# A change to a kernel

A Trainium2 kernel in Tile. Each change is traced through the code before it is run; then its result is given, and at the end why.

## The inputs

From the reference program:

~~~python
D_MODEL = 1024
BATCH = 1
SEQ = 512
DEPTH = 2
N_A = DEPTH // 2
N_B = DEPTH - N_A
N_VRES = max(N_A - 1, 0)
HEAD_DIM = 64
N_HEADS = D_MODEL // HEAD_DIM
D_FF = 4 * D_MODEL
DECAY_LORA = 64
AAA_LORA = 64
MV_LORA = 32
GATE_LORA = 160
Q_BLOCK = 128
N_MOD = 6
NORM_EPS = 1e-6
GN_EPS = 64e-5
L2_EPS = 1e-12
DEPTH_2 = 1
DN_HEADS = 8
DN_HEAD_DIM = 128
DN_WIDTH = DN_HEADS * DN_HEAD_DIM
CONV_K = 5
CHUNK = 64
MLA_HEADS = 8
Q_LORA = 512
KV_LORA = 256
NOPE_DIM = 128
ROPE_DIM = 64
V_DIM = 128
QK_DIM = NOPE_DIM + ROPE_DIM
MLA_WIDTH = MLA_HEADS * V_DIM
ROPE_THETA = 10000.0
N_EXPERTS = 16
CAPACITY_FACTOR = 2
D_EXPERT = 1024
N_BRANCHES = 2
EPS = 1e-6
IN_SPLITS = (3 * DN_WIDTH,
             DN_WIDTH,
             2 * DN_HEADS,
             2 * DN_HEADS,
             Q_LORA,
             KV_LORA,
             ROPE_DIM,
             N_BRANCHES * D_MODEL)
N_IN = sum(IN_SPLITS)
_drawn_inputs = setup_inputs
def setup_inputs(seed=0):
    out = dict(first_inputs(seed))
    for name, value in second_inputs(seed + 1).items():
        if name != "x":
            out[name + "_2"] = value
    return out
def setup_inputs(seed=0):
    import zlib
    import numpy as np
    out = dict(_drawn_inputs(seed))
    spreads = {}
    factors = {'rw_w1': 8.0,
     'rw_w2': 8.0,
     'rw_kk': 5.01,
     'rw_ka': 4.448,
     'rw_lnw': 4.926,
     'rw_lnb': 8.0,
     'kv_norm_g': 8.0,
     'kv_mod_b': 8.0,
     'kv_kg': 8.0,
     'fx_qg': 8.0,
     'final_g': 2.766,
     'b_mod_2': 3.941,
     'g_mix_2': 5.59,
     'a_log_2': 2.767,
     'dn_o_gain_2': 7.481,
     'q_gain_2': 8.0,
     'w_uq_2': 4.487,
     'kv_gain_2': 8.0,
     'g_ffn_2': 4.936}
    for name, (base, spread) in spreads.items():
        noise = np.random.default_rng([zlib.crc32(name.encode()), seed]).standard_normal(out[name].shape)
        drawn = base * np.exp(spread * noise) if base else spread * noise
        out[name] = __import__('jax').numpy.asarray(drawn.astype(out[name].dtype))
    for name, factor in factors.items():
        out[name] = (out[name] * factor).astype(out[name].dtype)
    return out
~~~

## The kernel

This version passes the check below. Parts that the changes do not touch are left out, as marked.

~~~python
import contextlib
import itertools
import numpy as _np
import concourse.bass as bass
import concourse.bacc as _bacc
import concourse.tile as _tile
from concourse import mybir
from concourse.bass_utils import run_bass_kernel_spmd as _run
F32 = mybir.dt.float32
F32R = mybir.dt.float32r
I32 = mybir.dt.int32
AF = mybir.ActivationFunctionType
OP = mybir.AluOpType
# ... lines 14 to 16 left out
D = 1024
# ... lines 18 to 21 left out
NG = 12
EPS = 1e-6
PL = 2
C1 = 3
BY = 50
SK = (0, 0)
SR = (0, 0)
SP0 = (2, 2)
SP1 = (0, 0)
SC = (0, 0)
SM = ((1, 1, 1, 1), (1, 1, 1, 1))
# ... lines 33 to 39 stand in the diff
    c["ident"] = _np.eye(128)
    c["ones"] = _np.ones((128, 128))
    s, t = (i % 64)[:, None], _np.arange(64)[None, :]
    c["gmask"] = _np.concatenate([s < t, s <= t], 1)
    s1 = _np.tile((_np.arange(512) % 64 != 0)[None], (128, 1))
    bo = _np.zeros((128, 8, 16))
    for p in range(8):
        bo[:64, p, 2 * p] = 1
        bo[64:, p, 2 * p + 1] = 1
    c["bo16"] = bo.reshape(128, 128)
    s2 = _np.concatenate([_np.zeros((128, 384)), _np.where(i[None, :] <= i[:, None], 0.0, -1e30)], 1)
# ... lines 51 to 55 left out
    c["gt"] = i[:, None] > i[None, :]
# ... lines 57 to 76 left out
_COLS = [
    ("c", 8), ("c_2", 8), ("mod_b", 96), ("norm_mix_g", 16), ("norm_mlp_g", 16),
# ... lines 79 to 84 left out
_HEADS = [("kv_kg", 64, 2), ("fx_qg", 64, 2), ("kv_fb", 16, 1)]
# ... lines 86 to 98 left out
class K:
    def __init__(self, tc, nc, A, coff, poff):
        self.tc, self.nc, self.A = tc, nc, A
# ... lines 102 to 104 left out
    def nm(self, s="t"):
        self.n += 1
        return f"{s}{self.n}"
    def s(self, dt=F32, shape=None):
        if self.fs:
            return self.fp.tile([128, 512], dt, name=self.nm("f"), tag="f")
        return self.sp.tile([128, 512] if shape is None else shape, dt, name=self.nm("s"), tag="s")
    def ps(self):
        return self.bank("f" if self.fb else "b")
# ... lines 114 to 120 left out
    def col(self, name, i=0, n=1):
        o = self.poff[name] + i
        return self.P[:, o:o + n]
    def open_weights(self, wel=2048):
        self.wel = wel
        self.wcm = self.tc.tile_pool(name=self.nm("wp"), bufs=2, side="right", reuse_waits="tile")
        self.wp = self.wcm.__enter__()
    def close_weights(self):
        self.wcm.__exit__(None, None, None)
    def wsplit(self, src, shape, lo_eng=None):
# ... lines 131 to 133 left out
        lo = self.wp.tile(shape, F32R, name=self.nm("wl"), tag="wl")
# ... lines 135 to 137 left out
        (lo_eng or nc.vector).tensor_tensor(lo, raw, hi.bitcast(F32), op=OP.subtract)
        return hi, lo
    def split(self, src, hi=None, lo=None, lo_eng=None):
        nc = self.nc
        hi = hi or self.s(F32R)
        lo = lo or self.s(F32R)
        nc.scalar.activation(hi, src, AF.Copy)
        (lo_eng or nc.vector).tensor_tensor(lo, src, hi.bitcast(F32), op=OP.subtract)
        return hi, lo
    def dense_fm(self, W, h, n0, n1, use, kt0=0):
        self.dense_cols(W, h, [[(c, min(128, n1 - c))] for c in range(n0, n1, 128)], use, kt0)
    def dense_cols(self, W, h, tiles, use, kt0=0):
# ... lines 150 to 152 left out
        for m0 in range(0, len(tiles), per):
# ... lines 154 to 163 left out
            hi, lo = self.wsplit([(slice(a, a + w), W[kt0 * 128:(kt0 + nk) * 128, c:c + w].rearrange("(k p) n -> p k n", p=128))
# ... lines 165 to 176 left out
    def dense_tmc(self, W, h, blocks, use):
# ... lines 178 to 180 left out
        for cb, runs in enumerate(blocks):
            pts = [self.ps() for _ in range(4)]
            ks = self.wel // 512
            for k0 in range(0, nk, ks):
# ... lines 185 to 189 left out
                hi, lo = self.wsplit(src, [128, kn, w])
# ... lines 191 to 228 left out
    def mod_gen(self, jobs):
        nc = self.nc
        steps = [(job, hb, kh, j) for job in jobs for hb in range(2) for kh in range(2) for j in (0, 2)]
        def load(i):
            (_, W, v, _, _), hb, kh, j = steps[i]
            raw = self.mq.tile([128, 2, 512], F32, name=self.nm("mr"), tag="mr", bufs=4)
            r0, c0 = kh * 512 + j * 128, v * 1024 + hb * 512
            nc.sync.dma_start(raw, W[r0:r0 + 256, c0:c0 + 512].rearrange("(k p) n -> p k n", p=128))
            return raw
        held = [load(i) for i in range(3)]
        for i, ((cn, W, v, bias, out), hb, kh, j) in enumerate(steps):
            if i + 3 < len(steps):
                held.append(load(i + 3))
            raw = held.pop(0)
            if kh + j == 0:
                pt = self.bank("m")
                if hb == 0:
                    tp = self.mq.tile([128, 32, 32], F32, name=self.nm("mt"), tag="mt", bufs=1)
            for d in range(2):
                q = slice(32 * (j + d), 32 * (j + d) + 32)
                nc.tensor.matmul(pt[q], self.crep[cn][:, kh * 4 + j + d, :], raw[:, d],
                                 start=(kh == 0), stop=(kh == 1), skip_group_check=True)
            if kh and j:
                nc.vector.transpose(tp[:, hb * 16:hb * 16 + 16, :].rearrange("p a b -> p (a b)"), pt)
                if hb:
                    po = self.bank("m")
                    nc.tensor.matmul(po[:, :32], self.cst("modsel"), tp[:, :, 0], start=True, stop=True)
                    for a in range(4):
                        q = slice(32 * a, 32 * a + 32)
                        nc.vector.tensor_tensor(out[q], po[q, a:32:4], bias[q], op=OP.add)
            yield
    def mod_vgen(self, jobs):
        nc = self.nc
        steps = [(job, hb, k) for job in jobs for hb in range(2) for k in range(0, 8, 2)]
        def load(i):
            (_, W, v, _, _), hb, k = steps[i]
            raw = self.mq.tile([128, 2, 512], F32, name=self.nm("mr"), tag="mr", bufs=4)
            c0 = v * 1024 + hb * 512
            nc.sync.dma_start(raw, W[k * 128:k * 128 + 256, c0:c0 + 512].rearrange("(k p) n -> p k n", p=128))
            return raw
        held = [load(i) for i in range(3)]
        for i, ((cn, W, v, bias, out), hb, k) in enumerate(steps):
            if i + 3 < len(steps):
                held.append(load(i + 3))
            raw = held.pop(0)
            if hb + k == 0:
                acc = self.mq.tile([128, 2, 512], F32, name=self.nm("mt"), tag="mt", bufs=1)
            for d in range(2):
                c = self.crep[cn][:, k + d, 0:1]
                if k + d == 0:
                    nc.vector.tensor_scalar(acc[:, hb], raw[:, d], c, None, op0=OP.mult)
                else:
                    nc.vector.scalar_tensor_tensor(acc[:, hb], raw[:, d], c, acc[:, hb], op0=OP.mult, op1=OP.add)
            if hb and k == 6:
                pt = self.bank("m")
                a3 = acc.rearrange("p h (m i) -> p (h m) i", i=128)
                for j in range(4):
                    q = slice(32 * j, 32 * j + 32)
                    nc.tensor.matmul(pt[q, 0:256], self.cst("ones")[:, 0:32], a3[:, :, q], start=True, stop=True,
                                     skip_group_check=True)
                nc.vector.transpose(acc[:, 0, 0:256], pt[:, 0:256])
                nc.vector.tensor_tensor(out, acc[:, 0, 0:256:32], bias, op=OP.add)
            yield
    def sumsq(self, xT, gain=None):
# ... lines 293 to 303 left out
        pt = self.ps()
# ... lines 305 to 307 left out
    def rstd_fm(self, xT, n=D):
        nc = self.nc
        pt = self.sumsq(xT)
        ln = self.s()
        nc.scalar.activation(ln, pt, AF.Ln, scale=1.0 / n, bias=self.cst("eps")[:, 0:1])
        r = self.s()
        nc.scalar.activation(r, ln, AF.Exp, scale=-0.5)
# ... lines 315 to 320 left out
        nc.scalar.activation(l1, p1, AF.Ln, scale=1.0 / D, bias=e)
        nc.scalar.activation(v, l1, AF.Exp, scale=-1.0)
        nc.vector.tensor_tensor(v, p2, v, op=OP.mult)
        nc.scalar.activation(l2, v, AF.Ln, scale=1.0 / D, bias=e)
        nc.vector.tensor_tensor(l2, l2, l1, op=OP.add)
        nc.scalar.activation(l2, l2, AF.Exp, scale=-0.5)
        nc.scalar.activation(l1, l1, AF.Exp, scale=-0.5)
        return l1, l2
    def norm_mod(self, xT, rstd, G, sh, new=None):
# ... lines 330 to 345 left out
    def rwkv(self, x_dram, G, sh, gt, xT):
        nc, tc, A = self.nc, self.tc, self.A
# ... lines 348 to 415 left out
        V = [[None, None] for _ in range(4)]
# ... lines 417 to 425 left out
        kT, CA = [], []
# ... lines 427 to 447 left out
        spr = self.spread(rinv[0:16], 16, 64)
# ... lines 449 to 451 left out
        def use_r(p, pt):
# ... lines 453 to 457 left out
            W = self.wp.tile([128, 8, 65], F32, name=self.nm("W"), tag="w65")
# ... lines 459 to 475 left out
            for tt in range(4):
                nc.tensor.matmul(pbon[:, tt * 16 + 2 * p:tt * 16 + 2 * p + 2], prod[:, tt * 128:tt * 128 + 128],
                                 self.cst("bo2"), start=(p == 0 and tt == 0), stop=(p == 7 and tt == 3),
                                 skip_group_check=True)
# ... lines 480 to 494 left out
        idn = self.cst("ident")
        Y = [[None, None] for tt in range(4)]
        with tc.tile_pool(name="rwb", bufs=2, side="right", reuse_waits="tile") as bp:
# ... lines 498 to 505 left out
            X, BKt, GB = [None, None], [None, None], [None, None]
            def prepare(hf):
# ... lines 508 to 511 left out
                for p in range(8):
# ... lines 513 to 516 left out
                    for hd in range(2):
                        q = slice(hd * 64, hd * 64 + 64)
                        for ci in range(4):
                            cs = slice(ci * 128, ci * 128 + 128)
                            nc.tensor.matmul(pts[hd][:, cs], bk[q, cs], ar[q, cs], start=(ci == 0), stop=(ci == 3),
                                             skip_group_check=True)
# ... lines 523 to 544 left out
                    dg = self.s()
# ... lines 546 to 548 left out
                    else:
                        for ci in range(4):
                            nc.scalar.activation(dg[:, ci * 128:ci * 128 + 128], idn, AF.Copy,
                                                 scale=WCp[:, p, hf * 4 + ci:hf * 4 + ci + 1])
# ... lines 553 to 600 left out
            def finish(tt, g):
                y = Y[tt][g]
                y3 = y.rearrange("p (h v) -> p h v", v=64)
                st = self.mp.tile([128, 8], F32, name=self.nm("st"), tag="st8", bufs=4)
                nc.vector.tensor_reduce(st, y3, axis=AX.X, op=OP.add)
                nc.vector.tensor_scalar(st, st, -1.0 / 64, None, op0=OP.mult)
                (nc.gpsimd if tt > 1 else nc.vector).tensor_tensor(y3, y3, st.unsqueeze(2).to_broadcast([128, 8, 64]), op=OP.add)
                sq = self.s()
                nc.scalar.activation(sq, y, AF.Square)
                nc.vector.tensor_reduce(var[:, tt, g], sq.rearrange("p (h v) -> p h v", v=64), axis=AX.X, op=OP.add)
                if tt < 2:
                    Y[tt][g] = self.keep(y)
# ... lines 613 to 616 left out
            SV = [new_sv(0), new_sv(1)]
# ... lines 618 to 622 left out
            for c in range(8):
# ... lines 624 to 659 left out
                if c < 7:
                    for g in range(2):
# ... lines 662 to 667 left out
                        last = nc.vector.tensor_tensor(SV[c + 1][g][0:64], pn[0:64], z[g][oq[g]], op=OP.add)
# ... lines 669 to 681 left out
        gt = gt()
        self.open_weights()
        g2 = self.wp.tile([128, 2, D], F32, name=self.nm("lw"), tag="wr")
        nc.sync.dma_start(g2[:, 0], A["rw_g2"][0:128])
        nc.sync.dma_start(g2[0:32, 1], A["rw_g2"][128:160])
        nc.scalar.activation(var, var, AF.Ln, scale=1.0 / 64, bias=self.cst("eps")[:, 1:2])
        nc.scalar.activation(var, var, AF.Exp, scale=-0.5)
        for tt in range(4):
            for g in range(2):
# ... lines 691 to 694 left out
                V[tt][g] = self.fetch(V[tt][g])
                v3 = V[tt][g].rearrange("p (h v) -> p h v", v=64)
                nc.gpsimd.tensor_tensor(v3, v3, bonus[:, tt, 8 * g:8 * g + 8].unsqueeze(2).to_broadcast([128, 8, 64]), op=OP.mult)
        z = []
        idn = self.cst("ident")
        for p in range(8):
            g, o = p // 4, (p % 4) * 128
            pa, pb, pg = self.ps(), self.ps(), self.ps()
            for tt in range(4):
                nc.tensor.transpose(pa[:, tt * 128:tt * 128 + 128], Y[tt][g][:, o:o + 128], idn)
                nc.tensor.transpose(pb[:, tt * 128:tt * 128 + 128], V[tt][g][:, o:o + 128], idn)
            fs = slice(p * 128, p * 128 + 128)
# ... lines 707 to 709 left out
            nc.scalar.activation(t, pa, AF.Identity, scale=self.col("rw_lnw", p), bias=self.col("rw_lnb", p))
            t2 = self.s()
            nc.vector.tensor_tensor(t2, pb, t, op=OP.add)
            t3 = self.s()
            nc.vector.tensor_tensor(t3, pg, t2, op=OP.mult)
            z.append(self.split(t3, lo_eng=nc.gpsimd))
# ... lines 716 to 720 left out
        def use_o(m, pt):
            nc.vector.scalar_tensor_tensor(xo[m], pt, gt[:, m:m + 1], xo[m], op0=OP.mult, op1=OP.add)
        self.dense_fm(A["rw_wo"], z, 0, D, use_o)
        return xo
    def mlp(self, xT, G, sh, gt, up, down, sp):
        nc = self.nc
        rstd = self.rstd_fm(xT)
        h = self.norm_mod(xT, rstd, G, sh)
        for q in range(4):
            u = []
            def use_u(m, pt):
# ... lines 732 to 735 left out
                u.append(self.split(sq))
                self.spare(sp[m % 2])
            self.dense_fm(up, h, q * 1024, q * 1024 + 1024, use_u)
            def use_d(m, pt):
                nc.vector.scalar_tensor_tensor(xT[m], pt, gt[:, m:m + 1], xT[m], op0=OP.mult, op1=OP.add)
                self.spare(sp[2 + m % 2])
            self.dense_fm(down, u, 0, D, use_d, kt0=q * 8)
        return xT
    def head_rms(self, pss, n=64):
        nc = self.nc
        r = self.s()
        nc.scalar.activation(r[0:16], pss[0:16], AF.Ln, scale=1.0 / n, bias=self.cst("eps")[0:16, 0:1])
        nc.scalar.activation(r[0:16], r[0:16], AF.Exp, scale=-0.5)
        return self.spread(r[0:16], 16, 64)
    def attend(self, units, score, finish, ahead=2):
        held = [score(u) for u in units[:ahead]]
        for i, u in enumerate(units):
            if i + ahead < len(units):
                held.append(score(units[i + ahead]))
            finish(u, *held[i])
            held[i] = None
    def dg(self):
# ... lines 758 to 763 stand in the diff
        def take(dst, pss):
            def use(p, pt):
                o = self.s()
                nc.scalar.activation(o, pt, AF.Copy)
                sq = self.s()
                nc.scalar.activation(sq, pt, AF.Square)
                nc.tensor.matmul(pss[0:16], self.cst("bo16")[:, p * 16:p * 16 + 16], sq, start=(p == 0), stop=(p == 7))
                dst.append(o)
            return use
        f = self.s()
        F = self.s()
        def use_f(m, pt):
            q = slice(0, 16)
            nc.vector.tensor_scalar(f[q], pt[q], self.col("kv_fb")[q], None, op0=OP.add)
            e = self.s()
            nc.vector.scalar_tensor_tensor(e[q], f[q], -1.0, f[q], op0=OP.mult, op1=OP.max)
            nc.scalar.activation(e[q], e[q], AF.Exp, scale=-1.0)
            nc.scalar.activation(e[q], e[q], AF.Ln, bias=1.0)
            nc.vector.scalar_tensor_tensor(f[q], f[q], 0.0, e[q], op0=OP.min, op1=OP.subtract)
            on = self.s()
# ... lines 784 to 806 stand in the diff
        qT, pss = [], self.ps()
        self.dense_fm(wqg, h, 0, D, take(qT, pss))
# ... lines 809 to 883 stand in the diff
        for k in range(KT):
            self.nc.sync.dma_start(d[k * 128:k * 128 + 128], xT[k])
        return d
    def keep(self, t, dt=F32):
        d = self.dp.tile([128, 512], dt, name=self.nm("kd"))
        self.nc.scalar.dma_start(d, t)
        return d
    def fetch(self, d, dt=F32, q=slice(0, 128)):
        t = self.s(dt)
        self.nc.sync.dma_start(t[q], d[q])
        return t
    @contextlib.contextmanager
    def behind(self, by=1000000, slots=True):
        tc = self.tc
        p, fs, fb = tc.cur_priority, self.fs, self.fb
        tc.cur_priority = p + by
        self.fs, self.fb = slots, True
        yield
        self.fs, self.fb = fs, fb
        tc.cur_priority = p
# ... lines 904 to 906 left out
    def dense_gen(self, chunks, ps, los):
        nc = self.nc
        def prepare(i):
# ... lines 910 to 918 left out
            return self.wsplit([(slice(a, a + w), W[kt0 * 128:(kt0 + nk) * 128, c:c + w].rearrange("(k p) n -> p k n", p=128))
                                for a, c, w in runs], [128, nk, o], los[i % len(los)])
        nxt = prepare(0)
        for i, (W, kt0, nk, tiles, h, use, tm) in enumerate(chunks):
            hi, lo = nxt
            h = h() if callable(h) else h
            if tm:
                wd = sum(w for _, w in tiles[0])
                outs = [(hi, lo, [(a[:, tt * 128:tt * 128 + 128], b[:, tt * 128:tt * 128 + 128]) for a, b in h], tt, 128, wd) for tt in range(4)]
            else:
                outs, o = [], 0
                for j, t in enumerate(tiles):
                    w = sum(w for _, w in t)
                    outs.append((hi[:, :, o:o + w], lo[:, :, o:o + w], h, j, w, 512))
                    o += w
            for n, (wh, wl, hh, j, rows, cols) in enumerate(outs):
                pt = ps()
                for k in range(nk):
                    a, b = hh[k]
                    tri = [(wh[:, k], a), (wl[:, k], a), (wh[:, k], b)]
                    for q, (x, y) in enumerate(tri):
# ... lines 940 to 950 left out
    def dn_gates(self, pt):
        nc, A = self.nc, self.A
# ... lines 953 to 957 left out
        nc.scalar.activation(rep[:, 0], rep[:, 0], AF.Exp)
        t = self.s()
        nc.vector.tensor_copy(t[0:32], pt[0:32])
        pt = self.ps()
        for tt in range(4):
# ... lines 963 to 968 left out
        nc.scalar.activation(e, e, AF.Exp, scale=-1.0)
# ... lines 970 to 994 left out
    def tri_inverse2(self, bp, UB):
# ... lines 996 to 1045 left out
        idn = self.cst("ident")
# ... lines 1047 to 1071 left out
    def dn_conv(self, m, pt):
# ... lines 1073 to 1075 left out
        nc.scalar.activation(y, pt, AF.Identity, scale=cw(2))
# ... lines 1077 to 1079 left out
        th = self.s()
        nc.scalar.activation(th, y, AF.Tanh, scale=0.5)
        nc.vector.scalar_tensor_tensor(y, th, 1.0, y, op0=OP.add, op1=OP.mult)
        return y
    def dn_group(self, bp, tiles, gi, gs, Zs, out):
        nc = self.nc
        idn = self.cst("ident")
        tl = tiles()
        qk, vT = tl[:8], tl[8:]
# ... lines 1089 to 1093 left out
        V, KTk = [], []
# ... lines 1095 to 1106 left out
        spr = self.spread(r[0:8], 8, 128)
        yield 3.0
        for i in (4, 0, 5, 1, 6, 2, 7, 3):
            rB = spr(i)
            nc.vector.tensor_tensor(qk[i], qk[i], rB, op=OP.mult)
            yield 0.3
        qT, kT = qk[0:4], qk[4:8]
# ... lines 1114 to 1158 left out
        col = lambda t, c, d, i: t[:, c, d * 8 + 4 * gi + i:d * 8 + 4 * gi + i + 1]
        for st in range(4):
# ... lines 1161 to 1221 left out
        st = self.mp.tile([128, 4, 4], F32, name=self.nm("so"), tag="so", bufs=2)
        rs = self.mp.tile([128, 4, 4], F32, name=self.nm("so"), tag="so", bufs=2)
        for tt in range(4):
# ... lines 1225 to 1227 left out
        nc.scalar.activation(rs, st, AF.Ln, scale=1.0 / 128, bias=self.cst("eps")[:, 0:1])
        nc.scalar.activation(rs, rs, AF.Exp, scale=-0.5)
        hg = self.mp.tile([128, 1], F32, name="hg", bufs=1)
        nc.vector.tensor_scalar(hg, self.col("dn_o_gain_2"), 0.5, None, op0=OP.mult)
        for tt in range(4):
# ... lines 1233 to 1243 left out
    def mixer(self, H, bpm, fpm):
        nc, tc, A = self.nc, self.tc, self.A
# ... lines 1246 to 1248 left out
        gpm = tc.tile_pool(name="gp", bufs=NG, side="right", reuse_waits="tile")
        self.gp = gpm.__enter__()
        W = A["w_in_2"]
# ... lines 1252 to 1284 left out
        self.open_psum(b=8)
# ... lines 1286 to 1337 left out
    def mla_gen(self, cks, H, out):
        nc, A = self.nc, self.A
        raw, nq, nk = [], [], []
        kr, tb, acc = [None], [None], [None]
        new = lambda dt=F32: self.gp.tile([128, 512], dt, name=self.nm("g"), tag="g")
        def use_c(m, pt):
# ... lines 1344 to 1347 left out
            i, n, dst, gain = (m, 2, nk, "kv_gain_2") if m < 2 else (m - 3, 4, nq, "q_gain_2")
# ... lines 1349 to 1366 left out
        Qd, Kt, V = [None] * 12, [], [[None] * 4 for _ in range(2)]
# ... lines 1368 to 1391 left out
        qt = [[(i * 192, 128)] for i in range(8)] + [[(p * 384 + 128, 64), (p * 384 + 320, 64)] for p in range(4)]
# ... lines 1393 to 1398 left out
        idn = self.cst("ident")
        QK, QR = {}, {}
# ... lines 1401 to 1406 left out
        def score(u):
            h, qt = u
# ... lines 1409 to 1415 left out
            pS = self.ps()
            nc.tensor.matmul(pS, qs[:, dq], ks, start=True, stop=False)
            nc.tensor.matmul(pS, QR[h // 2][q, dq], kr[0][q], start=False, stop=True)
            st = self.mp.tile([128, 4], F32, name=self.nm("st"), tag="st", bufs=8)
            nc.vector.tensor_reduce(st[:, 0:1], pS, axis=AX.X, op=OP.max, negate=True)
            L = self.s()
            nc.scalar.activation(L, pS, AF.Exp, bias=st[:, 0:1], accum_out=st[:, 1:2])
            nc.vector.reciprocal(st[:, 2:3], st[:, 1:2])
            dg = self.dg()
# ... lines 1425 to 1430 left out
        po = [None]
        def finish(u, L, dg):
            h, qt = u
            dq = slice(qt * 128, qt * 128 + 128)
            if qt == 0:
                po[0] = self.bank("m")
            pt = self.ps()
            for sb in range(4):
                ss = slice(sb * 128, sb * 128 + 128)
                nc.tensor.matmul(pt[:, ss], L[:, ss], dg, start=(sb == 0), stop=True, skip_group_check=True)
            t = self.s()
            if qt % 2:
                nc.scalar.activation(t, pt, AF.Copy)
            else:
                nc.vector.tensor_copy(t, pt)
            o = (h % 4) * 128
            for sb in range(4):
                nc.tensor.matmul(po[0][:, dq], V[h // 4][sb][:, o:o + 128], t[:, sb * 128:sb * 128 + 128],
                                 start=(sb == 0 and qt == 0), stop=(sb == 3), skip_group_check=True)
            if qt == 3:
                t = self.s()
                nc.scalar.activation(t, po[0], AF.Copy)
                out.append(self.keep(t))
# ... lines 1454 to 1470 left out
    def route(self, h):
        nc, A = self.nc, self.A
        idn = self.cst("ident")
# ... lines 1474 to 1481 left out
        st = self.mp.tile([128, 4, 2], F32, name="rst", bufs=1)
# ... lines 1483 to 1491 left out
        for tt in range(4):
# ... lines 1493 to 1500 left out
        on = self.s()
# ... lines 1502 to 1506 left out
        for tt in range(4):
# ... lines 1508 to 1511 left out
    def experts(self, h, ring):
        nc, A = self.nc, self.A
        idn = self.cst("ident")
        ht = []
        for tt in range(4):
            row = []
            for b in range(2):
# ... lines 1519 to 1521 left out
                hi, lo = self.s(F32R), self.s(F32R)
# ... lines 1523 to 1531 left out
        def gather(g):
# ... lines 1533 to 1537 left out
            for f in range(8):
                pt = self.ps()
                for tt in range(4):
                    hi, lo = ht[tt][f // 4]
# ... lines 1542 to 1546 left out
        gate = self.mp.tile([128, 8], F32, name="gate", bufs=1)
        def slots(g):
            pg = self.ps()
            for j in range(4):
# ... lines 1551 to 1556 left out
                for tt in range(4):
                    nc.tensor.transpose(pt[:, tt * 128:tt * 128 + 128], OH[g][tt][:, cs].bitcast(F32), idn)
                OT[pr] = self.s(F32R)
                nc.scalar.activation(OT[pr], pt, AF.Copy)
            nc.vector.tensor_copy(gate[0:64, 4 * g:4 * g + 4], pg[0:64, 8 * g:8 * g + 64:18])
            nc.vector.tensor_copy(gate[64:128, 4 * g:4 * g + 4], pg[64:128, 8 * g + 1:8 * g + 64:18])
# ... lines 1563 to 1565 left out
        for pr in range(8):
            g, co = pr // 4, (pr % 4) * 128
            G = [self.ps() for _ in range(2)]
            U = [self.ps() for _ in range(2)]
            for W, B in ((A["w_gate_2"], G), (A["w_up_2"], U)):
                for k0 in range(0, 8, 2):
                    for e in range(2):
                        w = ring()
                        nc.sync.dma_start(w, W[2 * pr + e, k0 * 128:k0 * 128 + 256].rearrange("(k p) n -> p k n", p=128))
                        q = slice(64 * e, 64 * e + 64)
                        for k in range(2):
                            for n in range(2):
                                nc.tensor.matmul(B[n][q], XE[g][k0 + k][:, co + 64 * e:co + 64 * e + 64], w[:, k, n * 512:n * 512 + 512],
                                                 start=(k0 + k == 0), stop=(k0 + k == 7), skip_group_check=True)
            if pr in (0, 2):
                slots(pr // 2)
            if pr == 1:
                gather(1)
                del ht
            HT = []
            for n in range(2):
                sg = self.s()
                nc.scalar.activation(sg, G[n], AF.Silu)
                hd = self.s()
                nc.vector.tensor_tensor(hd, U[n], sg, op=OP.mult)
                pt = self.ps()
                for j in range(4):
                    nc.tensor.transpose(pt[:, j * 128:j * 128 + 128], hd[:, j * 128:j * 128 + 128], idn)
# ... lines 1594 to 1597 left out
            for k0 in range(0, 8, 2):
                for e in range(2):
                    w = ring()
                    nc.sync.dma_start(w, A["w_down_2"][2 * pr + e, k0 * 128:k0 * 128 + 256].rearrange("(k p) n -> p k n", p=128))
                    q = slice(64 * e, 64 * e + 64)
                    for k in range(2):
                        kk = k0 + k
                        for n in range(2):
                            nc.tensor.matmul(Yp[n][q], HT[kk // 4][:, (kk % 4) * 128 + 64 * e:(kk % 4) * 128 + 64 * e + 64],
                                             w[:, k, n * 512:n * 512 + 512], start=(kk == 0), stop=(kk == 7), skip_group_check=True)
            for n in range(2):
                hi, lo = self.s(F32R), self.s(F32R)
                nc.scalar.activation(hi, Yp[n], AF.Copy, scale=gate[:, pr:pr + 1])
                nc.vector.scalar_tensor_tensor(lo, Yp[n], gate[:, pr:pr + 1], hi.bitcast(F32), op0=OP.mult, op1=OP.subtract)
                for j in range(4):
                    m = n * 4 + j
                    js = slice(j * 128, j * 128 + 128)
                    pt = self.ps()
                    nc.tensor.matmul(pt, hi[:, js], OT[pr], start=True, stop=False)
                    nc.tensor.matmul(pt, lo[:, js], OT[pr], start=False, stop=True)
# ... lines 1618 to 1622 left out
        return acc
    def begin(self, st, slots=66):
        tc, nc = self.tc, self.nc
        self.cp = st.enter_context(tc.tile_pool(name="cp", bufs=1))
        nC = sum(w for _, w in self.coff.values())
        self.C = self.cp.tile([128, nC], F32, name="C")
        nc.scalar.dma_start(self.C, self.A["C"])
        nP = sum(n for _, n in _COLS) + len(_HEADS)
        self.P = self.cp.tile([128, nP], F32, name="P")
        nc.scalar.dma_start(self.P, self.A["P"])
# ... lines 1633 to 1641 stand in the diff
        self.pp = self.ppm.__enter__()
    def close_psum(self):
        self.ppm.__exit__(None, None, None)
    def bank(self, tag):
        return self.pp.tile([128, 512], F32, name=self.nm("ps" + tag), tag=tag, bufs=self.pb[tag])
    def open_slots(self, slots):
        self.scm = self.tc.tile_pool(name=self.nm("sp"), bufs=slots, reuse_waits="tile")
        self.sp = self.scm.__enter__()
    def close_slots(self):
        self.scm.__exit__(None, None, None)
    def gain(self, g, sc):
        t = self.cp.tile([128, 8], F32, name=self.nm("gain"))
        self.nc.vector.scalar_tensor_tensor(t, sc, 1.0, g, op0=OP.add, op1=OP.mult)
        return t
    def affine(self, v, a, b):
        t = self.cp.tile([128, 8], F32, name=self.nm("aff"))
        self.nc.vector.tensor_scalar(t, v, a, b, op0=OP.mult, op1=OP.add)
        return t
    def mods(self, cn, W, b, vs, M):
        return [(cn, W, v, self.col(b[0], b[1] + v * 8, 8), M[:, v]) for v in vs]
    def spare(self, n):
        traced = self.nc.cur_bb.bb.instructions
        eng = mybir.EngineType.PE if self.done < 32 else PIN
        last = next(i for i in reversed(traced) if i.engine == eng)
        with self.behind(BY, slots=False), self.tc.issue_after(last):
            for _ in range(n):
                self.done += 1
                next(self.rest, None)
    def need(self, n):
        self.spare(max(0, 8 * n - self.done))
    def program(self, out):
        tc, nc, A, col = self.tc, self.nc, self.A, self.col
        with contextlib.ExitStack() as st:
            self.begin(st, 59)
            self.mod_setup()
            M0, M1, M2 = (self.cp.tile([128, 6, 8], F32, name=n) for n in ("M0", "M1", "M2"))
            MK = self.cp.tile([128, 2, 8], F32, name="MK")
            m0, m1, m2 = ("mod_b", 0), ("mod_b", 48), ("b_mod_2", 0)
            xT = self.load_x(A["xT"])
            self.run(self.mod_gen(self.mods("c", A["mod_w"][0], m0, (1, 0), M0)))
# ... lines 1682 to 1699 stand in the diff
            self.close_weights()
            self.mqm.__exit__(None, None, None)
            self.close_psum()
            self.open_psum(b=4, f=3, m=1)
            fpm = tc.tile_pool(name="fp", bufs=NF, side="right", reuse_waits="tile")
            self.fp = fpm.__enter__()
            self.open_weights(1024)
            bpm = tc.tile_pool(name="dnp", bufs=1, side="right", reuse_waits="tile")
            G = self.gain(col("g_mix_2", 0, 8), M2[:, 1])
            nc.vector.tensor_tensor(G, G, col("final_g", 0, 8), op=OP.mult)
            r1, r2 = self.rstd_twice(xT, col("final_g", 0, 8))
            h = self.norm_mod(xT, r2, G, M2[:, 0], lambda: self.fp.tile([128, 512], F32R, name=self.nm("f"), tag="f"))
            for k in range(KT):
                nc.vector.scalar_tensor_tensor(xT[k], xT[k], col("final_g", k), r1, op0=OP.mult, op1=OP.mult)
            xd = self.spill(xT)
            del xT, r1, r2
            H = [h]
            del h
            merged = self.mixer(H, bpm, fpm)
            left = tc.tile_pool(name="ringl", bufs=1, reuse_waits="tile")
            rl = left.__enter__()
            lr = lambda: rl.tile([128, 2, 1024], F32, name=self.nm("rg"), tag="rg", bufs=5)
            mh = [self.split(t, lo_eng=nc.gpsimd) for t in merged]
            xT = self.load_x(xd)
            gt = self.affine(M2[:, 2], 0.5, 0.0)
            def use_o(m, pt):
                nc.vector.scalar_tensor_tensor(xT[m], pt, gt[:, m:m + 1], xT[m], op0=OP.mult, op1=OP.add)
            self.dense_fm(A["w_out_2"], mh, 0, D, use_o)
            del mh
            self.close_weights()
            right = tc.tile_pool(name="ringr", bufs=1, side="right", reuse_waits="tile")
            rr = right.__enter__()
# ... lines 1732 to 1737 left out
            G = self.gain(col("g_ffn_2", 0, 8), M2[:, 4])
            rstd = self.rstd_fm(xT)
            h = []
            for k in range(KT):
                t = self.s()
                nc.vector.scalar_tensor_tensor(t, xT[k], G[:, k:k + 1], rstd, op0=OP.mult, op1=OP.mult)
                nc.scalar.activation(t, t, AF.Identity, bias=M2[:, 3, k:k + 1])
                h.append(t)
            xd = self.spill(xT)
            del xT
            acc = self.experts(h, ring)
            xT = self.load_x(xd)
            for k in range(KT):
                nc.vector.scalar_tensor_tensor(xT[k], acc[k], M2[:, 5, k:k + 1], xT[k], op0=OP.mult, op1=OP.add)
# ... lines 1752 to 1754 left out
            right.__exit__(None, None, None)
            left.__exit__(None, None, None)
            self.close_slots()
            self.close_psum()
    def load_x(self, ap):
        out = []
        for k in range(KT):
            x = self.s()
            self.nc.sync.dma_start(x, ap[k * 128:k * 128 + 128])
            out.append(x)
        return out
_DEV = [
    ("mod_w", "mod_w", None), ("kv_mod_w", "kv_mod_w", None), ("mlp_up", "mlp_up", None), ("mlp_down", "mlp_down", None),
    ("kv_w", "kv_w", None), ("pos", "positions_2", None),
    ("a_log_2", "a_log_2", "row"), ("dt_bias_2", "dt_bias_2", "row"),
] + [(n, n, 0) for n in (
    "rw_wr", "rw_wk", "rw_wv", "rw_wo", "rw_w1", "rw_w2", "rw_a1", "rw_a2", "rw_g1", "rw_g2", "fx_wqg", "fx_wo", "w_mod_2",
    "w_in_2", "w_uq_2", "w_ukv_2", "w_o_dn_2", "w_o_mla_2", "w_out_2", "w_router_2", "w_gate_2", "w_up_2", "w_down_2")]
def kernel(**inputs):
# ... lines 1774 to 1782 left out
    A, feed = {}, {}
    for n, a in arrays.items():
        nm = f"in_{n}_dram"
        A[n] = nc.dram_tensor(nm, a.shape, mybir.dt.from_np(a.dtype), kind="ExternalInput").ap()
# ... lines 1787 to 1793 left out
~~~

## The check

Each version is built for the chip and then run in the instruction-level simulator with its race detector on. The run must end, and the outputs must be finite and agree with the reference within bounds. A version can fail by a data race, a semaphore race, a deadlock, NaN or inf, wrong values, a read of memory that it has not written, or a refusal by the build. The simulator fills memory that was never written with NaN and refuses most reads of bytes that still belong to an earlier tile. Tile gives a tile its slot at its first write; tiles of one tag take their slots in the order in which the code first writes them, while other ready work may be reordered; a deadlock over slots is found when the kernel is built.

## Change 1, to the kernel above

~~~diff
--- before.py
+++ after.py
@@ -33,7 +33,11 @@
 PIN = mybir.EngineType.DVE
 SI = 16
 S_T = 0
-SF = (0, 0)
+BG = 50
+QB = 2
+PQ = 0
+GQ = (0, 1)
+AH = 2
 def _consts():
     c = {}
     i = _np.arange(128)
@@ -758,6 +762,13 @@
         return self.mp.tile([128, 128], F32, name=self.nm("dg"), tag="dg", bufs=4)
     def fox(self, xT, Gkv, shkv, G, sh, gt):
         nc, tc, A = self.nc, self.tc, self.A
+        self.close_weights()
+        self.mqm.__exit__(None, None, None)
+        self.close_psum()
+        self.open_psum(b=6, f=2)
+        vpm = tc.tile_pool(name="vp", bufs=1, side="right", reuse_waits="tile")
+        vp = vpm.__enter__()
+        self.open_weights(1024)
         rstd = self.rstd_fm(xT)
         h = self.norm_mod(xT, rstd, Gkv, shkv)
         kv_w, wqg = A["kv_w"], A["fx_wqg"]
@@ -784,23 +795,26 @@
             nc.vector.memset(on[q], 1.0)
             nc.vector.tensor_tensor_scan(F[q], on[q], f[q], 0.0, op0=OP.mult, op1=OP.add)
         self.dense_fm(kv_w, h, 2 * D, 2 * D + 16, use_f)
-        qd = self.dp.tile([16, 2, 512], F32, name="qd")
-        kd = self.dp.tile([16, 2, 512], F32, name="kd")
+        qd = self.dp.tile([16, 4, 512], F32, name="qd")
+        kd = self.dp.tile([16, 4, 512], F32, name="kd")
         on = self.s()
         nc.gpsimd.memset(on[0:16], 1.0)
-        nF = self.s()
-        nc.vector.tensor_scalar(nF[0:16], F[0:16], -1.0, None, op0=OP.mult)
-        nc.sync.dma_start(qd[:, 0, :], F[0:16])
-        nc.sync.dma_start(qd[:, 1, :], on[0:16])
-        nc.sync.dma_start(kd[:, 0, :], on[0:16])
-        nc.sync.dma_start(kd[:, 1, :], nF[0:16])
+        Fp = self.split(F)
+        for i, part in enumerate(Fp):
+            part = part[0:16].bitcast(F32)
+            nF = self.s()
+            nc.vector.tensor_scalar(nF[0:16], part, -1.0, None, op0=OP.mult)
+            for d, t, n in ((qd, part, i), (qd, on[0:16], 2 + i), (kd, on[0:16], i), (kd, nF[0:16], 2 + i)):
+                nc.sync.dma_start(d[:, n, :], t)
         kT, pss = [], self.ps()
         self.dense_fm(kv_w, h, 0, D, take(kT, pss))
         kr = self.head_rms(pss)
         V = [[None, None] for _ in range(4)]
         def use_v(cb, tt, pt):
-            V[tt][cb] = self.s()
-            nc.scalar.activation(V[tt][cb], pt, AF.Copy)
+            t = vp.tile([128, 4, 3, 64], F32, name=self.nm("V"), tag="v", bufs=8)
+            nc.gpsimd.memset(t[:, :, 1, :], 2.0)
+            nc.scalar.activation(t[:, :, 0:3:2, :], pt.rearrange("p (j b f) -> p j b f", b=2, f=64), AF.Copy)
+            V[tt][cb] = t.rearrange("p j b f -> p (j b f)")
         self.dense_tm(kv_w, h, D, 2 * D, use_v)
         h = self.norm_mod(xT, rstd, G, sh)
         cmask = self.mask(1)
@@ -809,75 +823,106 @@
         qg = self.mp.tile([128, 1], F32, name="qg")
         nc.vector.tensor_scalar(qg, self.col("fx_qg"), 0.125, None, op0=OP.mult)
         qr = self.head_rms(pss)
+        xd = self.spill(xT)
+        del xT
         th = []
         def use_g(m, pt):
             t = self.s()
             nc.scalar.activation(t, pt, AF.Tanh, scale=0.5)
             th.append(t)
-        self.dense_fm(wqg, h, D, 2 * D, use_g)
-        del h
         z = []
         idn = self.cst("ident")
-        po = {}
-        QA, KA = {}, {}
-        def prep(p):
-            for X, xT, spr, gain, ext in ((QA, qT, qr, qg, qd), (KA, kT, kr, self.col("kv_kg"), kd)):
-                rB = spr(p)
-                for hd in range(2):
-                    q = slice(hd * 64, hd * 64 + 64)
+        po, zz, QK = {}, {}, {}
+        qk = lambda n: vp.tile([128, 512], F32R, name=self.nm("qk"), tag=n, bufs=QB)
+        def gate(p):
+            with self.behind(BG, slots=False):
+                self.dense_fm(wqg, h, D + p * 128, D + p * 128 + 128, use_g)
+        t2 = [None, None]
+        def prep(hh):
+            p, hd = hh // 2, hh % 2
+            if hd == 0:
+                for k, (xT, spr, gain) in enumerate(((qT, qr, qg), (kT, kr, self.col("kv_kg")))):
                     t = self.s()
-                    nc.vector.scalar_tensor_tensor(t[0:64], xT[p][q], gain[q], rB[q], op0=OP.mult, op1=OP.mult)
-                    nc.sync.dma_start(t[64:66], ext[2 * p + hd])
-                    X[2 * p + hd] = t
+                    nc.vector.scalar_tensor_tensor(t, xT[p], gain, spr(p), op0=OP.mult, op1=OP.mult)
+                    xT[p] = None
+                    t2[k] = t
+            tq, tk = t2
+            lo, up = slice(0, 64), slice(64, 128)
+            q = (lo, up)[hd]
+            a, b, c, d = (qk(n) for n in "abcd")
+            nc.scalar.activation(a[lo], tq[q], AF.Copy)
+            nc.scalar.activation(c[lo], tk[q], AF.Copy)
+            nc.scalar.activation(b[up], tq[q], AF.Copy)
+            nc.scalar.activation(d[lo], tk[q], AF.Copy)
+            nc.sync.dma_start(a[64:68].bitcast(F32), qd[2 * p + hd])
+            nc.sync.dma_start(c[64:68].bitcast(F32), kd[2 * p + hd])
+            nc.gpsimd.tensor_tensor(b[lo], tq[q], (b if hd else a)[q].bitcast(F32), op=OP.subtract)
+            (nc.vector if hd else nc.gpsimd).tensor_tensor(d[up], tk[q], c[lo].bitcast(F32), op=OP.subtract)
+            QK[2 * p + hd] = a, b, c, d
+        gate(0)
         prep(0)
         def score(u):
             p, hd, qt = u
             hh = 2 * p + hd
-            if (hd, qt) == (0, 1) and p < 7:
-                prep(p + 1)
+            if qt == PQ and hh < 15:
+                prep(hh + 1)
+            if (hd, qt) == GQ and p < 7:
+                gate(p + 1)
             N = qt * 128 + 128
+            Np = max(N, 256)
+            a, b, c, d = QK[hh]
             pS = self.ps()
-            nc.tensor.matmul(pS[:, :N], QA[hh][0:66, N - 128:N], KA[hh][0:66, :N], start=True, stop=True)
-            b = cmask[:, 512 - N:]
+            nc.tensor.matmul(pS[:, :Np], a[0:68, N - 128:N], c[0:68, :Np], start=True, stop=False)
+            nc.tensor.matmul(pS[:, :Np], b[:, N - 128:N], d[:, :Np], start=False, stop=True)
+            if qt == 3:
+                QK[hh] = None
             st = self.mp.tile([128, 4], F32, name=self.nm("st"), tag="st", bufs=8)
             L = self.s()
-            nc.vector.tensor_tensor_reduce(L[:, :N], pS[:, :N], b, -1.0, 3e38, OP.add, OP.min, st[:, 0:1])
-            nc.scalar.activation(L[:, :N], L[:, :N], AF.Exp, scale=-1.0, bias=st[:, 0:1], accum_out=st[:, 1:2])
-            nc.vector.reciprocal(st[:, 2:3], st[:, 1:2])
-            dg = self.dg()
-            nc.gpsimd.tensor_scalar(dg, idn, st[:, 2:3], 0.5, op0=OP.mult, op1=OP.mult)
-            return L, dg
-        def finish(u, L, dg):
+            nc.vector.tensor_tensor_reduce(L[:, :N], pS[:, :N], cmask[:, 512 - N:], -1.0, 3e38, OP.add, OP.min, st[:, 0:1])
+            nc.scalar.activation(L[:, :N], L[:, :N], AF.Exp, scale=-1.0, bias=st[:, 0:1])
+            return L,
+        def finish(u, L):
             p, hd, qt = u
             hh = 2 * p + hd
             q = slice(hd * 64, hd * 64 + 64)
-            if (hd, qt) == (0, 0):
-                po[p] = self.ps()
+            if qt == 0:
+                po[hh] = self.ps()
             N = qt * 128 + 128
             pt = self.ps()
             for sb in range(qt + 1):
                 ss = slice(sb * 128, sb * 128 + 128)
-                nc.tensor.matmul(pt[:, ss], L[:, ss], dg, start=(sb == 0), stop=True, skip_group_check=True)
+                nc.tensor.transpose(pt[:, ss], L[:, ss], idn)
             t = self.s()
             if qt % 2:
                 nc.scalar.activation(t[:, :N], pt[:, :N], AF.Copy)
             else:
                 nc.vector.tensor_copy(t[:, :N], pt[:, :N])
-            vs = slice((hh % 8) * 64, (hh % 8) * 64 + 64)
+            o = (p % 4) * 192 + hd * 64
             for sb in range(qt + 1):
-                nc.tensor.matmul(po[p][q, qt * 128:N], V[sb][hh // 8][:, vs], t[:, sb * 128:sb * 128 + 128],
+                nc.tensor.matmul(po[hh][:, qt * 128:N], V[sb][hh // 8][:, o:o + 128], t[:, sb * 128:sb * 128 + 128],
                                  start=(sb == 0 and qt == 0), stop=(sb == qt), skip_group_check=True)
-            self.spare(SF[qt % 2])
-            if (hd, qt) == (1, 3):
-                zz = self.s()
-                nc.vector.scalar_tensor_tensor(zz, th[p], 1.0, po[p], op0=OP.add, op1=OP.mult)
-                z.append(self.split(zz, lo_eng=nc.gpsimd))
-        self.attend([(p, hd, qt) for p in range(8) for hd in range(2) for qt in range(4)], score, finish)
+            if qt == 3:
+                if hd == 0:
+                    zz[p] = self.s()
+                r = self.s()
+                nc.vector.reciprocal(r[q], po[hh][64 - hd * 64:128 - hd * 64])
+                nc.vector.scalar_tensor_tensor(zz[p][q], th[p][q], 1.0, po[hh][q], op0=OP.add, op1=OP.mult)
+                nc.gpsimd.tensor_tensor(zz[p][q], zz[p][q], r[q], op=OP.mult)
+                if hd:
+                    z.append(self.split(zz[p], lo_eng=nc.gpsimd))
+                    zz[p] = th[p] = None
+        self.attend([(p, hd, qt) for p in range(8) for hd in range(2) for qt in range(4)], score, finish, AH)
+        del h
+        xT = self.load_x(xd)
         def use_o(m, pt):
             nc.vector.scalar_tensor_tensor(xT[m], pt, gt[:, m:m + 1], xT[m], op0=OP.mult, op1=OP.add)
-        self.need(9)
-        gt = gt()
         self.dense_fm(A["fx_wo"], z, 0, D, use_o)
+        self.close_weights()
+        vpm.__exit__(None, None, None)
+        self.close_psum()
+        self.open_psum(b=5, f=2, m=1)
+        self.open_mq()
+        self.open_weights()
         return xT
     def spill(self, xT):
         d = self.dp.tile([D, 512], F32, name=self.nm("xd"))
@@ -1633,9 +1678,11 @@
         self.mp = st.enter_context(tc.tile_pool(name="mp", bufs=2))
         self.dp = st.enter_context(tc.tile_pool(name="dp", bufs=1, space=DRAM))
         self.open_psum(b=5, f=2, m=1)
-        self.mqm = tc.tile_pool(name="mq", bufs=1, side="right", reuse_waits="tile")
+        self.open_mq()
+        self.open_slots(slots)
+    def open_mq(self):
+        self.mqm = self.tc.tile_pool(name=self.nm("mq"), bufs=1, side="right", reuse_waits="tile")
         self.mq = self.mqm.__enter__()
-        self.open_slots(slots)
     def open_psum(self, **bufs):
         self.pb = bufs
         self.ppm = self.tc.tile_pool(name=self.nm("pp"), bufs=1, space=PSUM, reuse_waits="tile")
@@ -1682,18 +1729,17 @@
             G = self.gain(col("norm_mix_g", 0, 8), M0[:, 1])
             early = self.mods("c", A["mod_w"][0], m0, (2, 4, 3, 5), M0)
             late = (self.mods("c", A["kv_mod_w"], ("kv_mod_b", 0), (1, 0), MK)
-                    + self.mods("c", A["mod_w"][1], m1, (1, 0, 2, 4, 3, 5), M1)
-                    + self.mods("c_2", A["w_mod_2"], m2, (1, 0, 2, 4, 3, 5), M2))
-            self.rest, self.done = itertools.chain(self.mod_gen(early), self.mod_vgen(late)), 0
+                    + self.mods("c", A["mod_w"][1], m1, (1, 0, 2, 4, 3, 5), M1))
+            last = self.mods("c_2", A["w_mod_2"], m2, (1, 0, 2, 4, 3, 5), M2)
+            self.rest, self.done = itertools.chain(self.mod_gen(early), self.mod_vgen(late), self.mod_vgen(last)), 0
             xT = self.rwkv(A["xT"], G, M0[:, 0], lambda: self.affine(M0[:, 2], 1.0, 1.0), xT)
             self.need(4)
             G = self.gain(col("norm_mlp_g", 0, 8), M0[:, 4])
             xT = self.mlp(xT, G, M0[:, 3], self.affine(M0[:, 5], 1.0, 1.0), A["mlp_up"][0], A["mlp_down"][0], SM[0])
-            self.need(8)
+            self.need(12)
             Gk = self.gain(col("kv_norm_g", 0, 8), MK[:, 1])
             G = self.gain(col("norm_mix_g", 8, 8), M1[:, 1])
-            xT = self.fox(xT, Gk, MK[:, 0], G, M1[:, 0], lambda: self.affine(M1[:, 2], 1.0, 1.0))
-            self.need(12)
+            xT = self.fox(xT, Gk, MK[:, 0], G, M1[:, 0], self.affine(M1[:, 2], 1.0, 1.0))
             G = self.gain(col("norm_mlp_g", 8, 8), M1[:, 4])
             xT = self.mlp(xT, G, M1[:, 3], self.affine(M1[:, 5], 1.0, 1.0), A["mlp_up"][1], A["mlp_down"][1], SM[1])
             self.need(18)
~~~

### Trace

1. Hunks in order.
- Constants: `SF` goes; `BG`, `QB = 2`, `PQ = 0`, `GQ = (0, 1)`, `AH = 2` arrive.
- `fox` entry: closes weights, `mq`, PSUM; opens `b=6, f=2` and pool `vp`; weights open at 1024.
- `qd`, `kd` grow to [16, 4, 512]; `Fp = self.split(F)` feeds them.
- `use_v`: V tiles [128, 4, 3, 64], tag `v`, 8 slots, middle block 2.0.
- xT is spilled. `gate` runs per pair on tag `f`. `prep` runs per head with F32R tiles `a..d`. Scores take two matmuls. `finish` transposes, keeps `po[hh]` and normalises late. xT is reloaded and the pools are reopened.
- `open_mq` is factored out.
- `program`: `mod_vgen` is split into `late` and `last`; `need(12)` moves before `fox`; `gt` is passed as a tile.

2. Who writes `F` before `self.split(F)` reads it? `F = self.s()` is [128, 512]. The writer in `use_f` is `nc.vector.tensor_tensor_scan(F[q], on[q], f[q], 0.0, ...)` with `q = slice(0, 16)`. Lines 784 onward stand in the diff, and no other write to `F` appears between its allocation and the split. Partitions 0..15 are written. Partitions 16..127, 112 rows of 2 KiB, are not.

3. What does the split read? `split(src)` issues `nc.scalar.activation(hi, src, AF.Copy)` and `tensor_tensor(lo, src, hi.bitcast(F32), op=OP.subtract)`. With `src = F`, unsliced, both cover all 128 partitions. The slice `part[0:16]` is taken only afterwards, on the results. The removed lines read `F[0:16]` in both `tensor_scalar` and `dma_start`, so this wide read is new.

4. What do partitions 16..127 of that slot hold? Pool `sp` has 59 slots under tag `s`, opened in `begin` and not closed in `fox`. Before `fox`, `load_x` (8 tiles), `rwkv` and `mlp` allocate from it. `mlp` alone takes at least 4 × 8 × 2 = 64 split tiles for `u`, more than 59. The slot given to `F` at its scan has very probably carried an earlier tile; otherwise it was never written. The bytes at partitions 16..127 are therefore either an earlier tile's or unwritten. The check counts both as a failing read, and the simulator refuses the first outright. The ScalarE copy in `split(F)` makes that read on every schedule.

5. Can the build stop earlier, on PSUM? `b=6, f=2` is 8 banks, the full count per partition. Tag `m` is absent from `self.pb` inside `fox`, so any `bank("m")` there would fail. `self.spare(SF[...])` and `self.need(9)` are removed, and the printed `fox` lines call neither. `sumsq` uses `self.ps()`. The body of `spread` is left out. Its closures `qr`, `kr` take a bank per `spr(p)` call if they are matmuls.

6. Is `mq` closed with a live tile? `early` is 4 jobs × 8 steps = 32. `late` is 2 + 6 = 8 jobs, 64 steps. `need(12)` brings `done` to 96. After the 96th `next`, `mod_vgen(late)` is suspended at its final `yield`, with `held` drained because loads stop at `i + 3 < len(steps)`. `mod_vgen(last)` issues its three loads only on the 97th call, from the reopened `self.mq`. `need(18)` = 144 = 96 + 48 finishes it. This holds provided `done` has not passed 96 earlier. `mlp` spares 4 × 16 × 1 = 64 on top of at least 32. That gives exactly 96 if `need(4)` leaves 32; the `rwkv` spare calls are left out. M1[:, 2] is the third job of M1, written by step 72, before `affine` reads it.

7. PSUM slots in attention, tag `b`, 6 banks. `pS` is freed by its `tensor_tensor_reduce`, and `pt` by its copy. `po[hh]` lives four units and is freed at `qt == 3` before `po[hh+1]` is written in program order. At most `po`, `pt`, two `pS` and one spread bank are live, which is 5 of 6. `gate` uses tag `f` through `fb = True`. No slot cycle forms here.

8. Tags `a..d`, 2 slots each. `prep(hh+1)` runs at `score(hh, qt=0)` and needs the slot of head `hh-1`. Its last reader is `score(hh-1, 3)`, traced one unit earlier, and that score needs only a bank. Trips: `prep(0)` takes slot 0, `prep(1)` slot 1, `prep(2)` waits on head 0's `qt=3` matmuls, and `prep(15)` is the last by `hh < 15`. The wait always points backwards in program order.

9. SBUF growth: `vp` holds 8 × 3072 + 4 × 2 × 2048 = 40960 bytes. Closing `mq` returns 4 × 4096 + 4096 = 20480, and the weight element count halves. The full total needs left-out lines and cannot be formed.

10. Writers of the score operands. `a[0:68]` comes from `a[lo]` plus the DMA to 64:68, and `c` likewise. `b[up]`, `b[lo]`, `d[lo]`, `d[up]` cover 128 partitions, all 512 columns, so `Np = 256` at `qt = 0` reads written data. The sum is hi·hi + F terms, then lo_q·hi_k + hi_q·lo_k. The extra rows give Fhi_q + Flo_q − Fhi_k − Flo_k, which is correct.

11. Operand legality in `prep`. For `hd = 0`: `tq[lo]` with `a[lo]`, and `tk[lo]` with `c[lo]`, share start partition 0. For `hd = 1`: `tq[up]` with `b[up]` share 64. The last line gives VectorE `tk[up]` (start 64) and `c[lo]` (start 0). The Trainium skill, "VectorE: DVE Perf Modes", states that the compiler back end refuses a `tensor_tensor` whose SBUF inputs start at different partitions (NCC_IBIR297). Does the printed passing code conflict with that? `tensor_tensor(SV[c + 1][g][0:64], pn[0:64], z[g][oq[g]], ...)` has an offset operand, but the memory of `pn` is in left-out lines, so it settles nothing. The same page also describes such an instruction running on the chip, as a hang hazard with later VectorE instructions, which Tile orders with waits. Whether this check's build applies that back-end test is not shown, so a refusal is a real possibility that would precede the simulation.

12. `finish`. `V` columns `o:o+128` with `o = (p%4)*192 + hd*64` give [v, 2.0] for `hd = 0` and [2.0, v] for `hd = 1`; the last, p = 7, hd = 1, spans 640:768 of 768. The row sums ×2 land on the other half, read by `po[hh][64 - hd*64:128 - hd*64]`. Then (1 + tanh)·o / (2·sum) matches the old 0.5 factor. Only the first matmul into `po[hh]` has `start`, and later columns find clear bits and overwrite. `th[p]` is appended by `gate(p)` before `finish` at (p, 0, 3). `zz[p]` has both halves written before its split. The fp32 operand needs no cast.

13. Weighing. Step 4 is certain on every schedule once the simulator runs: `split(F)` reads 112 partitions that nothing wrote under the name `F`, early in `fox` and before any attention work. Step 11 would come first if the build enforces the equal-start rule on that VectorE line, but this depends on builder behaviour that is not shown. Space is unresolved. The forecast is a refused read of stale memory at the ScalarE copy in `self.split(F)`, with a build refusal as second candidate.

Verdict before the run: it reads memory that it has not written, or goes out of bounds (chance of passing: 3 in 100).

### Result

The version read memory that it had not written, or went out of bounds.

~~~text
RuntimeError: Attempt to read data for sbuf tensor s1300_6838 (id: 1020) accessed memory that's potentially conflicting with
  - s1265_6764 (line 115, 
~~~

## Trying a fix

Steps 2 to 4 found it. `s1300_6838`, the tile being read, is very likely `F`; `s1265_6764` is the conflicting tile, attributed to line 115, the `return self.sp.tile` in `s` after the change's four-line shift. The message is cut there.

~~~diff
--- before.py
+++ after.py
@@ -800,5 +800,7 @@
         on = self.s()
         nc.gpsimd.memset(on[0:16], 1.0)
-        Fp = self.split(F)
+        Fp = self.s(F32R), self.s(F32R)
+        nc.scalar.activation(Fp[0][0:16], F[0:16], AF.Copy)
+        nc.vector.tensor_tensor(Fp[1][0:16], F[0:16], Fp[0][0:16].bitcast(F32), op=OP.subtract)
         for i, part in enumerate(Fp):
             part = part[0:16].bitcast(F32)
~~~

Both reads of `F` now stop at partition 16, where the scan's writes stop, and the later slices `part[0:16]` match. The same two slots are taken in the same order, so space and slot cycles stay as built. The build evidently accepted the VectorE line of step 11, since the failure came at a read. What remains is a hidden race in attention or a wrong value further on; the recounted scores and sums speak against the latter. Chance of passing: 79 in 100.

The patched version passed the check.

The run confirms that narrowing the reads of `F` to partitions 0..15 ends the refused read, and that the attention code behind it passes too; the patched version was not run on a chip. The patch cures the fault: the same two tiles carry the same 16 rows, and the rows dropped were never used. It gives up nothing of the change, and the printed lines show no second place to mend.

## Why change 1 failed

The deciding rule is the check's: the simulator refuses most reads of bytes that still belong to an earlier tile, the ScalarE copy here among them, whether or not the result of that read is used. Before the change every printed read of `F` was sliced to `F[0:16]`, so the rows outside the scan's output were never touched.

By the code only the checker objects (not run on a chip): both instructions of the split are elementwise per partition, and `part[0:16]` discards rows 16..127 before any use.

The trace in hindsight. The forecast was right, and steps 2 to 4 decided it. The message settles step 4's alternative in favour of an earlier tile's bytes. Step 11's line with `tk[q]` and `c[lo]` stands unchanged in the patched version, so this build accepts it, although the Trainium skill, "VectorE: DVE Perf Modes", says the compiler back end refuses such inputs; its behaviour on a chip is not run. The space doubt of step 9 and the `done` doubt of step 6 close with that pass. Step 8 says that the earlier score "needs only a bank"; that holds for its matmuls, which are the readers of `a` to `d`, but the score as a whole also takes a slot for `L` and one for `st`. Steps 5, 6, 7, 9 and 11 rested partly on left-out lines.

To carry over. When a change hands a tile to a helper such as `split` that reads its argument whole, compare the bytes the tile's writers cover, partitions and columns alike, with those the helper reads. A slice taken on the helper's results does not narrow the read of its input.
